# A change to a kernel

A Trainium2 kernel in raw Bass. Each change is traced through the code before it is run; then its result is given, and at the end why.

## The inputs

From the reference program:

~~~python
D_MODEL = 1024
BATCH = 1
SEQ = 256
DEPTH = 1
DEC_BATCH = 1
DEC_SEQ = 64
PAST_LEN = 512
CHUNK = 64
Q_BLOCK = 128
FOX_HD = 64
FOX_HEADS = (D_MODEL // 2) // FOX_HD
FOX_W = FOX_HEADS * FOX_HD
DIFF_HD = 64
DIFF_HEADS = (D_MODEL // 2) // (2 * DIFF_HD)
DIFF_W = DIFF_HEADS * 2 * DIFF_HD
MIX_WIDTH = FOX_W + DIFF_W
OFF_FQ = 0
OFF_FK = OFF_FQ + FOX_W
OFF_FV = OFF_FK + FOX_W
OFF_FF = OFF_FV + FOX_W
OFF_DQ = OFF_FF + FOX_HEADS
OFF_DK = OFF_DQ + DIFF_W
OFF_DV = OFF_DK + DIFF_W
IN_COLS = OFF_DV + DIFF_W
NUM_BUCKETS = 32
MAX_DISTANCE = 128
N_EXPERTS = 32
TOP_K = 4
D_FF = D_MODEL
SWIGLU_LIMIT = 7.0
SWIGLU_ALPHA = 1.702
PLE_DIM = 256
NORM_EPS = 1e-6
SUBLN_EPS = 1e-5
NEG_INF = -1e30
FORGET_BIAS_INIT = 2.0
kernel_name = "fox_diff_hybrid_moe_stream_step"
_drawn_inputs = setup_inputs
def setup_inputs(seed: int = 0) -> dict:
    key = jax.random.key(seed)
    ks = iter(jax.random.split(key, 40))
    f32 = jnp.float32
    def nrm(shape, scale=1.0):
        return jax.random.normal(next(ks), shape, f32) * scale
    inp = {}
    inp["x_prompt"] = nrm((BATCH, SEQ, D_MODEL))
    inp["x_sample"] = nrm((DEC_BATCH, DEC_SEQ, D_MODEL))
    inp["p_prompt"] = nrm((DEPTH, BATCH, SEQ, PLE_DIM))
    inp["p_sample"] = nrm((DEPTH, DEC_BATCH, DEC_SEQ, PLE_DIM))
    inp["cache_fox_k"] = nrm((DEPTH, DEC_BATCH, PAST_LEN, FOX_HEADS, FOX_HD))
    inp["cache_fox_v"] = nrm((DEPTH, DEC_BATCH, PAST_LEN, FOX_HEADS, FOX_HD))
    inp["cache_fox_logf"] = jax.nn.log_sigmoid(FORGET_BIAS_INIT + nrm((DEPTH, DEC_BATCH, PAST_LEN, FOX_HEADS)))
    inp["cache_diff_k"] = nrm((DEPTH, DEC_BATCH, PAST_LEN, DIFF_HEADS, 2, DIFF_HD))
    inp["cache_diff_v"] = nrm((DEPTH, DEC_BATCH, PAST_LEN, DIFF_HEADS, 2 * DIFF_HD))
    inp["g_mix"] = 1.0 + nrm((DEPTH, D_MODEL), 0.02)
    inp["w_in"] = nrm((DEPTH, D_MODEL, IN_COLS), D_MODEL ** -0.5)
    inp["b_forget"] = FORGET_BIAS_INIT + nrm((DEPTH, FOX_HEADS), 0.1)
    inp["diff_lambda"] = nrm((DEPTH, 4, DIFF_HD), 0.1)
    inp["diff_subln_g"] = 1.0 + nrm((DEPTH, 2 * DIFF_HD), 0.02)
    inp["rel_bias_table"] = nrm((NUM_BUCKETS, DIFF_HEADS), 0.1)
    inp["w_o"] = nrm((DEPTH, MIX_WIDTH, D_MODEL), MIX_WIDTH ** -0.5)
    inp["g_ffn"] = 1.0 + nrm((DEPTH, D_MODEL), 0.02)
    inp["w_router"] = nrm((DEPTH, D_MODEL, N_EXPERTS), D_MODEL ** -0.5)
    inp["b_router"] = nrm((DEPTH, N_EXPERTS), 0.01)
    inp["w_gate"] = nrm((DEPTH, N_EXPERTS, D_MODEL, D_FF), D_MODEL ** -0.5)
    inp["b_gate"] = nrm((DEPTH, N_EXPERTS, D_FF), 0.01)
    inp["w_up"] = nrm((DEPTH, N_EXPERTS, D_MODEL, D_FF), D_MODEL ** -0.5)
    inp["b_up"] = nrm((DEPTH, N_EXPERTS, D_FF), 0.01)
    inp["w_down"] = nrm((DEPTH, N_EXPERTS, D_FF, D_MODEL), D_FF ** -0.5)
    inp["b_down"] = nrm((DEPTH, N_EXPERTS, D_MODEL), 0.01)
    inp["g_ple"] = 1.0 + nrm((DEPTH, D_MODEL), 0.02)
    inp["w_ple_gate"] = nrm((DEPTH, D_MODEL, D_MODEL), D_MODEL ** -0.5)
    inp["w_ple_proj"] = nrm((DEPTH, PLE_DIM, D_MODEL), PLE_DIM ** -0.5)
    inp["g_final"] = 1.0 + nrm((D_MODEL,), 0.02)
    return inp
def setup_inputs(seed=0):
    import zlib
    import numpy as np
    out = dict(_drawn_inputs(seed))
    spreads = {}
    factors = {'b_gate': 8.0, 'b_up': 8.0, 'b_down': 8.0, 'g_ple': 44.966, 'g_final': 7.454}
    for name, (base, spread) in spreads.items():
        noise = np.random.default_rng([zlib.crc32(name.encode()), seed]).standard_normal(out[name].shape)
        drawn = base * np.exp(spread * noise) if base else spread * noise
        out[name] = jnp.asarray(drawn.astype(out[name].dtype))
    for name, factor in factors.items():
        out[name] = (out[name] * factor).astype(out[name].dtype)
    return out
~~~

## The kernel

This version passes the check below. Parts that the changes do not touch are left out, as marked.

~~~python
from contextlib import ExitStack
import itertools
import math
import numpy as np
import concourse.bass as bass
from concourse import mybir
F32 = mybir.dt.float32
BF16 = mybir.dt.bfloat16
I32 = mybir.dt.int32
U32 = mybir.dt.uint32
ALU = mybir.AluOpType
ACT = mybir.ActivationFunctionType
AXX = mybir.AxisListType.X
P = 128
D = 1024
DC = D // P
SEQ, DEC, PAST = 256, 64, 512
NTOK = SEQ + DEC
ROWS = [128, 128, 64]
COL = [64, 192, 0]
NT = 3
FH, HD = 8, 64
DH = 4
GW = 512
CHUNK = 64
OFF_FF = 3 * GW
NEG = -1e30
SCALE = 1.0 / math.sqrt(HD)
LAMBDA_INIT = 0.8 - 0.6 * math.exp(-0.3 * 0)
EPS, SUB_EPS = 1e-6, 1e-5
NE, TOPK = 32, 4
LIMIT, ALPHA = 7.0, 1.702
NB, MAXD = 32, 128
KEYS = PAST + NTOK
SLOTS = 64
RUNS = NTOK // SLOTS
EXTRA = NTOK * TOPK // (SLOTS + 1) + 1
STATIC = 4
DOUBLES = (6, 18)
ND = len(DOUBLES)
BASE = NE + ND
RIDERS = tuple(d + k + 1 for k, d in enumerate(DOUBLES))
ITEMS = BASE + EXTRA
COLS = ITEMS + 2
FAR = 4096
RING = 8
PPI = 6
GROUP = 4
LAST = (4, 5, 6, 7, 0, 1)
QC = 4
CHUNK_SLOTS = 8
SC = [(0, 128), (128, 384), (384, 960)]
SW = 960
BC = [(512, 640), (384, 640), (0, 576)]
BW = 640
def t5_ranges():
# ... lines 57 to 59 left out
    for rel in rels:
# ... lines 61 to 63 left out
        b = (nb if rel > 0 else 0) + (n if n < me else min(large, nb - 1))
        if out and out[-1][0] == b:
            out[-1][2] = rel
        else:
            out.append([b, rel, rel])
    return out, rels[0]
def build(nc, A, O):
    ctx = ExitStack()
    with ctx:
        def sb(name, shape, dt=F32):
            return ctx.enter_context(nc.sbuf_tensor(name, shape, dt))
        def sem(name):
            return ctx.enter_context(nc.semaphore(name))
        ps = ctx.enter_context(nc.psum_tensor("ps", [P, 8, 512], F32))
        psf = ps[:, :, :].rearrange("p b n -> p (b n)")
        ring = sb("ring", [P, RING, DC * 512])
        X = sb("X", [P, NT, D])
        H = sb("H", [P, NT, D])
        hT = sb("hT", [P, DC, NTOK])
        area = sb("area", [P, 9216])
        def piece4(slot):
            return ring[:, slot, :].rearrange("p (c n) -> p c n", c=QC)
        def piece(slot):
            return ring[:, slot, :].rearrange("p (c n) -> p c n", c=DC)
# ... lines 88 to 99 left out
        S = ring[:, 1, 0:4 * SW].rearrange("p (b n) -> p b n", b=4)
# ... lines 101 to 103 left out
        CT = ring[0:FH, 5, 3072:3072 + KEYS]
        a = 0
        def cut(n):
            nonlocal a
            a += n
            return area[:, a - n:a]
# ... lines 110 to 124 left out
        L = cut(NT * NE).rearrange("p (t n) -> p t n", t=NT)
# ... lines 126 to 147 left out
        prow = area[:, 9216 - NT * 256:9216].rearrange("p (t n) -> p t n", t=NT)
        assert a <= 9216 - NT * 256 and all(d % GROUP == GROUP - 2 for d in DOUBLES)
        ident = sb("ident", [P, P])
        below = sb("below", [P, P])
# ... lines 152 to 160 left out
        LF = sb("LF", [P, NT, FH])
        LC = sb("LC", [P, 4, FH])
# ... lines 163 to 203 left out
        yscr = nc.dram_tensor("expert_rows", [NTOK * TOPK * 2, GW], F32, kind="Internal").ap()
        cscr = nc.dram_tensor("running_logs", [FH, KEYS], F32, kind="Internal").ap()
        rvec = nc.dram_tensor("rel_vector", [DH, 768], F32, kind="Internal").ap()
        rscr = nc.dram_tensor("rel_by_distance", [DH, P, 769], F32, kind="Internal").ap()
# ... lines 208 to 217 left out
        hT_ps, hT_sb = sem("hT_ps"), sem("hT_sb")
        kc_ps, kc_sb = sem("kc_ps"), sem("kc_sb")
        ff_ps, zabs, lse, lf_ok = sem("ff_ps"), sem("zabs"), sem("lse"), sem("lf_ok")
        ct_ps, ct_sb = sem("ct_ps"), sem("ct_sb")
        u_ps, u_sb = sem("u_ps"), sem("u_sb")
        kr_ps, kr_sb = sem("kr_ps"), sem("kr_sb")
        s_ps, s_sb, exp_ok, prob_ok = sem("s_ps"), sem("s_sb"), sem("exp_ok"), sem("prob_ok")
        pt_ps, pt_sb, o_ps, o_sb = sem("pt_ps"), sem("pt_sb"), sem("o_ps"), sem("o_sb")
        sub_ss, sub_rstd, mixed_ok = sem("sub_ss"), sem("sub_rstd"), sem("mixed_ok")
        wo_ps, x1_ok = sem("wo_ps"), sem("x1_ok")
        hn_ps, hn_sb = sem("hn_ps"), sem("hn_sb")
        lg_ps, mask_ok, pos_ps, need_ps, top_ok, w_exp = sem("lg_ps"), sem("mask_ok"), sem("pos_ps"), sem("need_ps"), sem("top_ok"), sem("w_exp")
        y_out = sem("y_out")
        items_ok, scatter_turn = sem("items_ok"), sem("scatter_turn")
        wst = [sem(f"wst{i}") for i in range(RING)]
        piece_used = sem("piece_used")
        pick_ok, sel_ok, rows_ps, num_ps, rows_sb, rownum_ok = [sem(n) for n in ("pick_ok", "sel_ok", "rows_ps", "num_ps", "rows_sb", "rownum_ok")]
        tokT_ps, tok_ok, actT_ps, actT_ok = [sem(n) for n in ("tokT_ps", "tok_ok", "actT_ps", "actT_ok")]
        g_sb, sig_ok, up_sb, act_ok = sem("g_sb"), sem("sig_ok"), sem("up_sb"), sem("act_ok")
        lane_ps, tally_ps = sem("lane_ps"), sem("tally_ps")
        zero_ok, zero_out = sem("zero_ok"), sem("zero_out")
        pickw_ok, pickT_ps, pickT_sb, ret_ps = sem("pickw_ok"), sem("pickT_ps"), sem("pickT_sb"), sem("ret_ps")
        y_sb, rowi_ok, y_dma, yrow_free = sem("y_sb"), sem("rowi_ok"), sem("y_dma"), sem("yrow_free")
        pair_ok, need_ok, rank_ps, table_ps = sem("pair_ok"), sem("need_ok"), sem("rank_ps"), sem("table_ps")
        tail_in = [sem(f"tail_in{i}") for i in range(4)]
        yg = [[sem(f"yg{i}_{k}") for k in range(TOPK)] for i in range(NT)]
        x2_ok, pT_ps, pT_sb, pj_ps, pj_sb, gt_ps, tg_ok, x3_ok = [sem(n) for n in ("x2_ok", "pT_ps", "pT_sb", "pj_ps", "pj_sb", "gt_ps", "tg_ok", "x3_ok")]
        block = ctx.enter_context(nc.Block())
        OFF_D = OFF_FF + FH
        OFF = {(1, "q"): OFF_D, (1, "k"): OFF_D + GW, (1, "v"): OFF_D + 2 * GW, (0, "q"): 0, (0, "k"): GW, (0, "v"): 2 * GW}
        PRODUCTS = [(1, "q", 0), (1, "k", 0),
                    (1, "q", 1), (1, "k", 1), (1, "v", 0), (1, "v", 1), (1, "v", 2),
                    (1, "q", 2), (1, "k", 2),
                    (1, "q", 3), (1, "k", 3), (0, "v", 0),
                    (0, "q", 0), (0, "k", 0), (0, "v", 1),
                    (0, "v", 2), (0, "q", 1), (0, "k", 1),
                    (0, "q", 2), (0, "k", 2),
                    (0, "q", 3), (0, "k", 3)]
        BEFORE, EARLY = 2, 7
        FILL = [5, 2, 3, 3, 3, 2, 2, 0, 0]
        FILLED = [BEFORE + sum(FILL[:p]) for p in range(len(FILL) + 1)]
        assert FILLED[-1] == len(PRODUCTS)
        CHUNKS = [i for i, (x, kind, m) in enumerate(PRODUCTS) if kind != "v"]
        def product_bank(i):
            return (4, 7, 4, 7, 5, 6, 4)[i] if i < EARLY else 7
        def bank_before(i):
            return max([k for k in range(i) if product_bank(k) == product_bank(i)], default=None)
        def chunk(k):
            o = (k % CHUNK_SLOTS) * DC * P
            return chunks[:, o:o + DC * P].rearrange("p (c n) -> p c n", c=DC)
        def out_bank(i):
            return 6 + (i % 2 if i >= 8 else 0)
        def score_bank(u):
            return 2 * (u % 2)
        OUT_PRE = 10 * 16
        w_in = A["w_in"][0].rearrange("(c p) n -> p c n", p=P)
        w_o = A["w_o"][0].rearrange("(c p) n -> p c n", p=P)
        wexp = [A[n][0].rearrange("e (h p c) n -> e h p c n", h=2, c=QC) for n in ("w_gate", "w_up", "w_down")]
        UNITS = [(1, u // 2, u % 2) for u in range(8)] + [(0, h // 2, h % 2) for h in range(8)]
        OUTS = [(2 * i, 2 * i + 1) for i in range(DH)] + [(8 + h,) for h in range(FH)]
        OUT_OF = {u: i for i, us in enumerate(OUTS) for u in us}
        NU, NO = len(UNITS), len(OUTS)
        PAIRS = NU // 2
        def outs_of(p):
            return [i for i, us in enumerate(OUTS) if 0 <= p < PAIRS and us[0] // 2 == p]
        def lin(i, m, a=0):
            reg, c, step = i
            return c * m + a if reg is None else reg * (step * m) + (c * m + a)
        def item(i, d=0):
            return (i[0], i[1] + d, i[2])
        def at(c):
            return (None, c, 1)
        def slot_of(q):
            return q % RING
        def gate_bank(t):
            return (0, 2, 6)[t]
        def ple_bank(t):
            return (3, 6, 3)[t]
        FIRST = at(0)
        G_BANK, U_BANK, Y_BANK, ROWS_BANK, TOK_BANK, ACT_BANK, TAB_BANK, NUM_BANK = range(8)
        POS_BANKS, COUNT_BANK = (5, 5, 3), 4
        def down(tile, n):
            return tile[n * SLOTS:(n + 1) * SLOTS, :]
        @block.sync
        def _(sp):
            sp.dma_start(X[:, 0:2, :], A["x_prompt"][0].rearrange("(t p) n -> p t n", p=P)).then_inc(x_in, 16)
            sp.dma_start(X[0:DEC, 2, :], A["x_sample"][0]).then_inc(x_in, 16)
            for x, n in enumerate(("cache_fox_k", "cache_diff_k")):
                sp.dma_start(kcache[x], A[n].rearrange(RE[n], p=P)).then_inc(kc_in[x], 16)
            sp.dma_start(wff[:, :, :], w_in[:, :, OFF_FF:OFF_FF + FH]).then_inc(ff_in, 16)
            sp.dma_start(LC[:, :, :], A["cache_fox_logf"][0, 0].rearrange("(t p) h -> p t h", p=P)).then_inc(ff_in, 16)
            def load_chunk(k):
                x, kind, m = PRODUCTS[CHUNKS[k]]
                o = OFF[x, kind] + m * P
                sp.dma_start(chunk(k), w_in[:, :, o:o + P]).then_inc(wqk[k % CHUNK_SLOTS], 16)
            def load_values(x):
                sp.dma_start(wv, w_in[:, :, OFF[x, "v"]:OFF[x, "v"] + GW]).then_inc(wv_in, 16)
            for k in range(4):
                load_chunk(k)
            load_values(1)
            for k in range(4, CHUNK_SLOTS):
                load_chunk(k)
            for x, n in enumerate(("cache_fox_v", "cache_diff_v")):
                sp.dma_start(vcache[x], A[n].rearrange(RE[n], p=P)).then_inc(vc_in, 16)
            def load(e, s, slot):
                src = wexp[s // 2][bass.ds(e, 1), s % 2].rearrange("a p c n -> (a p) c n") if not isinstance(e, int) else wexp[s // 2][e, s % 2]
                sp.dma_start(piece4(slot), src).then_inc(wst[slot], 16)
            def load_logs(h):
                if h >= 2:
                    sp.wait_ge(s_sb, 2 * DH + h - 1)
                sp.dma_start(logs[:, h % 2, :], cscr[h:h + 1, :].to_broadcast([P, KEYS])).then_inc(logs_in[h % 2], 16)
            sp.wait_ge(ct_sb, 1)
            sp.dma_start(cscr[:, :], CT).then_inc(logs_out, 16)
            sp.wait_ge(logs_out, 16)
            load_logs(0)
            load_logs(1)
            sp.wait_ge(zero_ok, 1)
            sp.dma_start(yscr.rearrange("(p r) n -> p r n", p=P), zrow.unsqueeze(1).to_broadcast([P, NTOK * TOPK * 2 // P, GW])).then_inc(zero_out, 16)
            sp.wait_ge(u_ps, EARLY)
            load_values(0)
            for k in range(CHUNK_SLOTS, len(CHUNKS)):
                sp.wait_ge(u_ps, CHUNKS[k - CHUNK_SLOTS] + 1)
                load_chunk(k)
            for h in range(2, FH):
                load_logs(h)
            sp.wait_ge(u_ps, len(PRODUCTS))
            for h in range(2):
# ... lines 345 to 366 left out
            def loaded(i):
                return sp.value_load(loadtab[0:1, bass.ds(lin(i, 1), 1)], min_val=0, max_val=NE - 1)
            def load_all(ld):
                e = loaded(ld)
                for s in range(PPI):
                    sp.wait_ge(piece_used, lin(ld, PPI, s + 1 - RING))
                    load(e, s, slot_of(ld[1] * PPI + s))
# ... lines 374 to 384 left out
            def rows_back(t):
                r = ROWS[t]
                src = yscr[2 * t * P * TOPK:2 * (t * P + r) * TOPK, :].rearrange("(p k h) n -> p k (h n)", k=TOPK, h=2)
                sp.wait_ge(piece_used, nl * PPI + (t + 1))
                for k in range(TOPK):
                    sp.dma_start(Yg[t][0:r, k, :], src[:, k, :]).then_inc(yg[t][k], 16)
# ... lines 391 to 408 left out
            def link(ins):
                nonlocal n
                n += 1
                ins.then_inc(pool_seq, 1)
                pool.wait_ge(pool_seq, n)
            def tri(tile, base, width, op, fill):
                return g.affine_select(out=tile, in_=tile, compare_op=op, fill=fill, base=base,
                                       pattern=[[1, width]], channel_multiplier=-1)
# ... lines 417 to 427 left out
            def power(tile, width, scale, eps, src_sem, src_n, dst_sem):
                pool.wait_ge(src_sem, src_n)
                link(g.tensor_scalar(tile, tile, scale, eps, ALU.mult, ALU.add))
                g.tensor_tensor(tile, tile, half[0:tile.shape[0], 0:width], ALU.pow).then_inc(dst_sem, 1)
            def norm_power(k, t):
                power(ss[0:ROWS[t], k, t:t + 1], 1, 1.0 / D, EPS, sumsq, NT * k + t + 1, rstd_ok)
# ... lines 434 to 500 left out
        def _(act_e):
            s = nc.scalar
            n = 0
            def link(ins):
                nonlocal n
                n += 1
                ins.then_inc(act_seq, 1)
                act_e.wait_ge(act_seq, n)
# ... lines 509 to 512 left out
            def squares(k, t):
                r = ROWS[t]
                out = H[0:r, t, :] if k < 2 else Yg[t][0:r, k - 2, :]
                s.activation(out, X[0:r, t, :], ACT.Square, accum_out=ss[0:r, k, t:t + 1]).then_inc(sumsq, 1)
            def evac_T(k, gi):
                for j, c in enumerate((4, 5, 6, 7, 0, 1, 2, 3)):
                    act_e.wait_ge(hT_ps, DC * k + j + 1)
                    s.activation(hT[:, c, :], ps[:, c, 0:NTOK], ACT.Copy, scale=gT[:, 8 * gi + c:8 * gi + c + 1]).then_inc(hT_sb, 1)
            act_e.wait_ge(x_in, 32)
            for t in range(NT):
                squares(0, t)
            s.dma_start(bf[:, :], A["b_forget"].to_broadcast([P, FH])).then_inc(small_in, 16)
            s.dma_start(dlam, A["diff_lambda"].rearrange("a b c -> a (b c)").to_broadcast([P, 4 * HD])).then_inc(small_in, 16)
            s.dma_start(subg[:, :], A["diff_subln_g"].to_broadcast([P, P])).then_inc(small_in, 16)
            s.dma_start(br[:, :], A["b_router"].to_broadcast([P, NE])).then_inc(small_in, 16)
            s.dma_start(gE[:, :, :], A["g_ffn"][0].rearrange("(h p c) -> p h c", h=2, c=QC)).then_inc(small_in, 16)
            s.dma_start(wr[:, :, :], A["w_router"][0].rearrange("(c p) n -> p c n", p=P)).then_inc(small_in, 16)
            act_e.wait_ge(gT_sb, 1)
            evac_T(0, 0)
            act_e.wait_ge(zabs, 1)
            act_e.wait_ge(consts, 2)
            link(s.activation(z[:, 2, :], z[:, 1, :], ACT.Exp, scale=-1.0))
            s.activation(z[:, 3, :], z[:, 2, :], ACT.Ln, bias=ones[:, 0:1]).then_inc(lse, 1)
            def evac_product(i):
                x, kind, m = PRODUCTS[i]
                act_e.wait_ge(u_ps, i + 1)
                b = product_bank(i)
                if kind == "q":
                    ins = s.activation(qT[x][:, m, :], ps[:, b, 0:NTOK], ACT.Copy, scale=SCALE)
                elif kind == "k":
                    ins = s.activation(kT[x][:, m, PAST:KEYS], ps[:, b, 0:NTOK], ACT.Copy)
                elif m < 2:
                    ins = s.activation(vnew[x][:, m, :], ps[:, b, :], ACT.Copy)
                else:
                    for n in range(2):
                        ins = s.activation(vnew[x][0:DEC, m, n * 256:(n + 1) * 256], down(ps[:, b, 0:256], n), ACT.Copy)
                ins.then_inc(u_sb, 1)
            for i in range(BEFORE):
                evac_product(i)
            act_e.wait_ge(zabs, 2)
            s.activation(lam[:, 2:4], lam[:, 0:2], ACT.Exp).then_inc(lse, 1)
            def evac_PT(i):
                act_e.wait_ge(pt_ps, i + 1)
                if i >= 2:
                    act_e.wait_ge(o_ps, i - 1)
                s.activation(PTs[:, i % 2, 0:384], ps[:, 4, 0:384], ACT.Copy)
                s.activation(PTs[:, i % 2, 384:640], ps[:, 5, 0:256], ACT.Copy)
                s.activation(PTs[0:64, i % 2, 640:704], ps[0:64, 5, 256:320], ACT.Copy).then_inc(pt_sb, 1)
            def evac_O(i):
                act_e.wait_ge(o_ps, i + 1)
                w, c0 = (P, GW + i * P) if i < DH else (HD, (i - DH) * HD)
                for t in range(NT):
                    r = ROWS[t]
                    u = OUTS[i][0]
                    last = s.activation(H[0:r, t, c0:c0 + w], ps[0:r, out_bank(i), t * P:t * P + w], ACT.Copy,
                                        scale=ri[0:r, u, t:t + 1])
                last.then_inc(o_sb, 1)
            def exponents(u):
                act_e.wait_ge(s_sb, u + 1)
                for t in range(NT):
                    r = ROWS[t]
                    v = S[0:r, u % 4, SC[t][0]:SC[t][1]]
                    last = s.activation(v, v, ACT.Exp, bias=mx[0:r, u, t:t + 1], accum_out=rs[0:r, u, t:t + 1])
                last.then_inc(exp_ok, 1)
            for p in range(PAIRS + 1):
                fills = iter(range(FILLED[p], FILLED[p + 1]))
                outs = outs_of(p - 1)
                for i in itertools.islice(fills, 1):
                    evac_product(i)
                last = p == PAIRS - 1
                if p < PAIRS and not last:
                    exponents(2 * p)
                if not outs:
                    exponents(1)
                for j, o in enumerate(outs):
                    evac_PT(o)
                    if j == 0 and last:
                        exponents(2 * p)
                    if j == 0 and p < PAIRS:
                        exponents(2 * p + 1)
                    for i in itertools.islice(fills, 1):
                        evac_product(i)
                    evac_O(o)
                for i in fills:
                    evac_product(i)
            for j, c in enumerate((4, 5, 6, 7, 0, 1, 2, 3)):
                act_e.wait_ge(hT_ps, DC + j + 1)
                s.activation(hT[:, c, :], ps[:, c, 0:NTOK], ACT.Copy).then_inc(hT_sb, 1)
            for t in range(NT):
                act_e.wait_ge(x1_ok, 2 * (t + 1))
                squares(1, t)
            for t in range(NT):
                r = ROWS[t]
                act_e.wait_ge(top_ok, t + 1)
                s.activation(w4[0:r, t, :], top[0:r, t, 0:TOPK], ACT.Exp, bias=wsum[0:r, 0, t:t + 1],
                             accum_out=wsum[0:r, 1, t:t + 1]).then_inc(w_exp, 1)
            def token_rows(i):
                act_e.wait_ge(rows_ps, lin(i, 1, 1))
                s.activation(tok_rows, ps[:, ROWS_BANK, :], ACT.Copy).then_inc(rows_sb, 1)
            def gate_sigmoid(i):
                act_e.wait_ge(g_sb, lin(i, 1, 1))
                s.activation(sig, gate, ACT.Sigmoid, scale=ALPHA).then_inc(sig_ok, 1)
            def act_columns(i):
                act_e.wait_ge(actT_ps, lin(i, 1, 1))
                s.activation(actT.rearrange("p c n s -> p (c n s)"), ps[:, ACT_BANK, :], ACT.Copy).then_inc(actT_ok, 1)
            def down_rows(i):
                act_e.wait_ge(yrow_free, lin(i, 1, 1))
                s.activation(yrow, ps[:, Y_BANK, :], ACT.Copy).then_inc(y_sb, 1)
            def trip(i, ld=None):
                gate_sigmoid(i)
                token_rows(item(i, 1))
                act_columns(i)
                act_e.wait_ge(piece_used, lin(ld or i, PPI, 6))
                down_rows(i)
            def double(k):
                a, b = at(RIDERS[k] - 1), at(RIDERS[k])
                token_rows(b)
                gate_sigmoid(a)
                gate_sigmoid(b)
                act_columns(a)
                token_rows(item(b, 1))
                act_e.wait_ge(lane_ps, 3 * k + 3)
                down_rows(a)
                act_columns(b)
                act_e.wait_ge(piece_used, PPI * DOUBLES[k] + 6)
                down_rows(b)
            token_rows(FIRST)
            act_e.wait_ge(pT_ps, 1)
            act_e.wait_ge(tok_ok, 1)
            s.activation(pT[0], ps[:, ACT_BANK, 0:NTOK], ACT.Copy)
            s.activation(pT[1], ps[:, Y_BANK, 0:NTOK], ACT.Copy).then_inc(pT_sb, 1)
            trip(FIRST)
            act_e.wait_ge(items_ok, 1)
            nl = act_e.value_load(cnti[0:1, 0:1], min_val=NE - 1, max_val=NE + EXTRA - 1)
            n1 = nl + ND
            with act_e.Fori(0, DOUBLES[0] - 1) as j:
                trip((j, 1, 1))
            double(0)
            with act_e.Fori(DOUBLES[0], DOUBLES[1] - 1) as j:
                trip((j, 2, 1), (j, 1, 1))
            double(1)
            with act_e.Fori(DOUBLES[1], nl - 1) as j:
                trip((j, 3, 1), (j, 1, 1))
            def side_rows(t):
                act_e.wait_ge(pj_ps, t + 1)
                if t < 2:
                    ins = s.activation(ple[:, t, :], psf[:, ple_bank(t) * 512:(ple_bank(t) + 2) * 512], ACT.Copy)
                else:
                    for h in range(2):
                        ins = s.activation(ple[0:DEC, t, h * GW:(h + 1) * GW], down(ps[:, ple_bank(t), :], h), ACT.Copy)
                ins.then_inc(pj_sb, 1)
# ... lines 664 to 673 left out
            def evac_tile(t):
                r = ROWS[t]
                act_e.wait_ge(hT_ps, 2 * DC + t + 1)
                for c in range(DC):
                    ins = s.activation(hT[:, c, COL[t]:COL[t] + r], ps[:, 4 + c // 4, (c % 4) * P:(c % 4) * P + r],
                                       ACT.Copy, scale=gT[:, 16 + c:17 + c])
                ins.then_inc(hT_sb, 1)
# ... lines 681 to 684 left out
            for t in range(NT):
                r = ROWS[t]
                for h in range(2):
# ... lines 688 to 691 left out
                    s.activation(tsig[0:r, h * GW:(h + 1) * GW], src, ACT.Sigmoid, scale=ss[0:r, 2, t:t + 1] if t < 2 else 1.0).then_inc(tg_ok, 1)
                    if h == 0 and t + 1 < NT:
                        evac_tile(t + 1)
                act_e.wait_ge(x3_ok, t + 1)
                squares(3, t)
        @block.tensor
        def _(pe):
            T = nc.tensor
            def mm(out, lhsT, rhs, first, last):
                return T.matmul(out, lhsT, rhs, start=first, stop=last)
# ... lines 702 to 704 left out
            def rows_to_T(k, order, guard):
                for c in order:
                    guard(c)
                    for t in range(NT):
                        r = ROWS[t]
                        last = T.transpose(ps[:, c, COL[t]:COL[t] + r], H[0:r, t, c * P:(c + 1) * P], ident[0:r, 0:r])
                    last.then_inc(hT_ps, 1)
            def cached_keys(x, guard):
                pe.wait_ge(kc_in[x], 16)
                for m in range(4):
                    guard(m)
                    for t in range(4):
                        last = T.transpose(ps[:, 4 * x + m, t * P:(t + 1) * P], kcache[x][:, t, m * P:(m + 1) * P], ident[:, :])
                    last.then_inc(kc_ps, 1)
# ... lines 719 to 749 left out
            def project(i):
                x, kind, m = PRODUCTS[i]
                b = product_bank(i)
                if kind == "v":
                    pe.wait_ge(wv_in, 16 * (2 - x))
                else:
                    k = CHUNKS.index(i)
                    pe.wait_ge(wqk[k % CHUNK_SLOTS], 16 * (k // CHUNK_SLOTS + 1))
                if bank_before(i) is not None:
                    pe.wait_ge(u_sb, bank_before(i) + 1)
                elif b in (5, 6):
                    pe.wait_ge(ct_sb, 1)
                for c in range(DC):
                    if kind != "v":
                        last = mm(ps[:, b, 0:NTOK], chunk(k)[:, c, :], hT[:, c, :], c == 0, c == DC - 1)
                    elif m < 2:
                        last = mm(ps[:, b, :], hT[:, c, COL[m]:COL[m] + P], wv[:, c, :], c == 0, c == DC - 1)
                    else:
                        for n in range(2):
                            last = mm(down(ps[:, b, 0:256], n), hT[:, c, 0:DEC], wv[:, c, n * 256:(n + 1) * 256], c == 0, c == DC - 1)
                last.then_inc(u_ps, 1)
            pe.wait_ge(kc_sb, 8)
            for i in range(BEFORE):
                project(i)
            cumsums()
            def scores(p):
                x, m, hb = UNITS[2 * p]
                pe.wait_ge(u_sb, PRODUCTS.index((x, "k", m)) + 1)
                if p > 0:
                    pe.wait_ge(s_sb, 2 * p)
                parts = []
                for t in range(NT):
                    lo, hi = SC[t]
                    key0 = {0: PAST + DEC, 1: PAST + DEC, 2: 0}[t]
                    cuts = [lo] + ([512] if lo < 512 < hi else []) + [hi]
                    for a0, a1 in zip(cuts, cuts[1:]):
                        parts.append((t, a0, a1, key0 + a0 - lo))
                for n, (t, a0, a1, k0) in enumerate(parts):
                    r = ROWS[t]
                    for hb in range(2):
                        pb, o = 64 * hb, 512 * score_bank(hb)
                        last = mm(psf[0:r, o + a0:o + a1], qT[x][pb:pb + HD, m, COL[t]:COL[t] + r], kT[x][pb:pb + HD, m, k0:k0 + a1 - a0], True, True)
                        if n == len(parts) - 1:
                            last.then_inc(s_ps, 1)
            def transpose_probs(i):
                pe.wait_ge(prob_ok, i + 1)
                if i >= 1:
                    pe.wait_ge(pt_sb, i)
                B = S[:, OUTS[i][0] % 4, :]
                for j in range(3):
                    T.transpose(ps[:, 4, j * P:(j + 1) * P], B[:, j * P:(j + 1) * P], ident[:, :])
                for j in range(4):
                    T.transpose(ps[:, 5, j * DEC:(j + 1) * DEC], B[0:DEC, 384 + j * P:384 + (j + 1) * P], ident[0:DEC, 0:DEC])
                T.transpose(ps[0:DEC, 5, 4 * DEC:5 * DEC], B[0:DEC, 896:960], ident[0:DEC, 0:DEC]).then_inc(pt_ps, 1)
            def values(i):
                x, w, c0 = (1, P, i * P) if i < DH else (0, HD, (i - DH) * HD)
                pe.wait_ge(pt_sb, i + 1)
                b = out_bank(i)
                if i == 9:
                    pe.wait_ge(u_sb, len(PRODUCTS))
                elif i > 0:
                    pe.wait_ge(o_sb, i - 1 if i > 9 else i)
                PT = PTs[:, i % 2, :]
                mm(ps[:, b, 0:w], PT[:, 0:P], vnew[x][:, 0, c0:c0 + w], True, True)
                mm(ps[:, b, P:P + w], PT[:, P:2 * P], vnew[x][:, 0, c0:c0 + w], True, False)
                mm(ps[:, b, P:P + w], PT[:, 2 * P:3 * P], vnew[x][:, 1, c0:c0 + w], False, True)
                for j in range(4):
                    mm(ps[0:DEC, b, 2 * P:2 * P + w], PT[:, 384 + j * DEC:384 + (j + 1) * DEC], vcache[x][:, j, c0:c0 + w], j == 0, False)
                mm(ps[0:DEC, b, 2 * P:2 * P + w], PT[0:DEC, 640:704], vnew[x][0:DEC, 2, c0:c0 + w], False, True).then_inc(o_ps, 1)
            def new_key_rows():
                pe.wait_ge(u_sb, len(PRODUCTS))
                pe.wait_ge(s_sb, NU)
                for g8 in range(8):
                    x, m = g8 // 4, g8 % 4
                    if g8 >= 4:
                        pe.wait_ge(kr_sb, 2 * (g8 - 3))
                    for t in range(NT):
                        r = ROWS[t]
                        last = T.transpose(ps[0:r, g8 % 4, t * P:(t + 1) * P], kT[x][:, m, PAST + COL[t]:PAST + COL[t] + r], ident[:, :])
                    last.then_inc(kr_ps, 1)
            for p in range(PAIRS + 1):
                if p < PAIRS:
                    scores(p)
                if p == 1:
                    pe.wait_ge(u_sb, EARLY)
                    pe.wait_ge(ct_sb, 1)
                    pe.wait_ge(vc_in, 32)
                fills = iter(range(FILLED[p], FILLED[p + 1]))
                for i in itertools.islice(fills, 1):
                    project(i)
                for o in outs_of(p - 1):
                    transpose_probs(o)
                    for i in itertools.islice(fills, 1):
                        project(i)
                    values(o)
                for i in fills:
                    project(i)
                if p == PAIRS - 1:
                    new_key_rows()
            pe.wait_ge(o_sb, NO)
            pe.wait_ge(mixed_ok, 1)
            pe.wait_ge(kr_sb, 16)
            rows_to_T(1, (4, 5, 6, 7, 0, 1, 2, 3), lambda c: None)
            def project_out(t, h):
                r = ROWS[t]
                for c in range(DC):
                    last = mm(ps[0:r, 2 * t + h, :], hT[:, c, COL[t]:COL[t] + r], wout[h][:, c, :], c == 0, c == DC - 1)
                last.then_inc(wo_ps, 1)
            def project_out_sample():
                for c in range(DC):
                    for h in range(2):
                        last = mm(down(ps[:, 4, :], h), hT[:, c, 0:DEC], wout[h][:, c, :], c == 0, c == DC - 1)
                        if c == DC - 1:
                            last.then_inc(wo_ps, 1)
            def normed_to_T(t):
                r = ROWS[t]
                if t > 0:
                    pe.wait_ge(hn_sb, t)
                for c in range(DC):
                    pe.wait_ge(x1_ok, 2 * t + 1 + c // 4)
                    last = T.transpose(ps[:, 6 + c // 4, (c % 4) * P:(c % 4) * P + r], X[0:r, t, c * P:(c + 1) * P], ident[0:r, 0:r])
                last.then_inc(hn_ps, 1)
            def logits(t):
                r = ROWS[t]
                pe.wait_ge(hn_sb, t + 1)
                pe.wait_ge(x1_ok, t + 1)
                for c in range(DC):
                    last = mm(ps[0:r, t, 0:NE], hT[:, c, COL[t]:COL[t] + r], wr[:, c, :], c == 0, c == DC - 1)
                last.then_inc(lg_ps, 1)
            pe.wait_ge(hT_sb, 2 * DC)
            pe.wait_ge(wout_in, 32)
            project_out(0, 0)
            project_out(0, 1)
            project_out(1, 0)
            normed_to_T(0)
            project_out(1, 1)
            pe.wait_ge(small_in, 16 * 6)
            logits(0)
            normed_to_T(1)
            project_out_sample()
            logits(1)
            normed_to_T(2)
            logits(2)
            def positions(t, t2):
                r = ROWS[t]
                pe.wait_ge(mask_ok, t2 + 1)
                return mm(ps[0:r, POS_BANKS[t], t * NE:(t + 1) * NE], (ones if t2 < t else below)[0:ROWS[t2], 0:r], mask[0:ROWS[t2], t2, :], t2 == 0, t2 == t)
            def counts(t):
                r = ROWS[t]
                pe.wait_ge(mask_ok, t + 1)
                return mm(ps[:, COUNT_BANK, NT * NE:NT * NE + 1], mask4[0:r, t, :], ones[0:r, 0:1], t == 0, t == NT - 1)
            pe.wait_ge(x1_ok, 2 * NT)
            for t, t2 in ((0, 0), (1, 0), (1, 1), (2, 0), (2, 1)):
                positions(t, t2)
            for t in range(NT):
                pe.wait_ge(mask_ok, t + 1)
                if t == 2:
                    counts(0)
                    counts(1)
# ... lines 909 to 912 left out
            def gather(i):
                pe.wait_ge(pick_ok, lin(i, 1, 1))
                for t in range(NT):
                    r = ROWS[t]
                    for n in range(2):
                        last = mm(down(ps[:, ROWS_BANK, :], n), pick[0:r, t, :], H[0:r, t, n * GW:(n + 1) * GW], t == 0, t == NT - 1)
                last.then_inc(rows_ps, 1)
                for t in range(NT):
                    r = ROWS[t]
                    for n in range(2):
                        last = mm(down(ps[:, NUM_BANK, 0:1], n), pick[0:r, t, :], slotc[0:r, t:t + 1], t == 0, t == NT - 1)
                last.then_inc(num_ps, 1)
            def columns_of(rows, b):
                for c in range(QC):
                    last = T.transpose(ps[:, b, c * P:(c + 1) * P], rows[:, c::QC], ident[:, :])
                return last
            def tokens(i):
                pe.wait_ge(rows_sb, lin(i, 1, 1))
                columns_of(tok_rows, TOK_BANK).then_inc(tokT_ps, 1)
            def bias(r, b):
                for n in range(2):
                    mm(down(ps[:, b, :], n), sel, bparts[:, r, n * GW:(n + 1) * GW], True, False)
            def rows_of(ld, s, stat, b):
                w = piece4(slot_in(ld, s))
                for c in range(QC):
                    for n in range(2):
                        last = mm(down(ps[:, b, :], n), stat[:, c, s % 2, :], w[:, c, n * GW:(n + 1) * GW], False, s % 2 == 1 and c == QC - 1)
                return last
            def slot_in(ld, s):
                return LAST[s] if ld[2] == 1 and ld[0] is not None else slot_of(ld[1] * PPI + s)
            def wait_piece(ld, s):
                reg, c, step = ld
                if reg is None:
                    pe.wait_ge(wst[slot_in(ld, s)], 16 * ((c * PPI + s) // RING + 1))
                elif step == GROUP:
                    pe.wait_ge(wst[slot_in(ld, s)], reg * (16 * GROUP * PPI // RING) + 16 * ((c * PPI + s) // RING + 1))
                else:
                    pe.wait_ge(wst[LAST[s]], reg * 16 + 16 * (((NE - 2) * PPI + s) // RING + 1 + c - (NE - 2)))
            def product(ld, s, stat, b):
                wait_piece(ld, s)
                rows_of(ld, s, stat, b).then_inc(piece_used, 1)
# ... lines 954 to 1020 left out
            def side_columns():
                pe.wait_ge(tail_in[2], 32)
                for c in range(2):
                    for t in range(NT):
                        r = ROWS[t]
                        last = T.transpose(ps[:, (ACT_BANK, Y_BANK)[c], COL[t]:COL[t] + r], prow[0:r, t, c * P:(c + 1) * P], ident[0:r, 0:r])
                last.then_inc(pT_ps, 1)
            def tables():
                side_columns()
                pe.wait_ge(pair_ok, 1)
                mm(ps[0:1, TAB_BANK, 128:128 + EXTRA], eid, pairs, True, True)
                mm(ps[:, TAB_BANK, 160:160 + EXTRA], pair_of, pairs, True, True).then_inc(table_ps, 1)
# ... lines 1033 to 1061 left out
            def project_ple(t):
                r = ROWS[t]
                b = ple_bank(t)
                for c in range(2):
                    for h in range(2):
                        out = ps[0:r, b + h, :] if t < 2 else down(ps[:, b, :], h)
                        last = mm(out, pT[c][:, COL[t]:COL[t] + r], wproj[:, c, h * GW:(h + 1) * GW], c == 0, c == 1)
                last.then_inc(pj_ps, 1)
            def returned(t):
                r = ROWS[t]
                for h in range(2):
                    out = ps[:, (0, 6)[t] + h, :] if t < 2 else down(ps[:, Y_BANK, :], h)
                    last = mm(out, down(pickT, h)[:, COL[t]:COL[t] + r], down(yrow, h), True, True)
                last.then_inc(ret_ps, 1)
            def tile_to_T(t):
                r = ROWS[t]
                if t < 2:
                    pe.wait_ge(x2_ok, t + 1)
                else:
                    pe.wait_ge(rows_ok, 2 * NT + 1)
                rows = X[0:r, t, :] if t < 2 else rows2[0:r, :]
                for c in range(DC):
                    last = T.transpose(ps[:, 4 + c // 4, (c % 4) * P:(c % 4) * P + r], rows[:, c * P:(c + 1) * P], ident[0:r, 0:r])
                last.then_inc(hT_ps, 1)
# ... lines 1086 to 1119 left out
            for t in range(NT):
# ... lines 1121 to 1131 left out
                for h in range(2):
                    for c in range(DC):
                        last = mm(ps[0:r, gate_bank(t) + h, :], hT[:, c, COL[t]:COL[t] + r], wple[:, c, h * GW:(h + 1) * GW], c == 0, c == DC - 1)
                    last.then_inc(gt_ps, 1)
                    if h == 0 and t + 1 < NT:
                        tile_to_T(t + 1)
        @block.vector
        def _(dve):
            V = nc.vector
            n = 0
            def link(ins):
                nonlocal n
                n += 1
                ins.then_inc(dve_seq, 1)
                dve.wait_ge(dve_seq, n)
            def scaled_rows(k, t):
                r = ROWS[t]
                dve.wait_ge(rstd_ok, NT * k + t + 1)
                return V.tensor_scalar(H[0:r, t, :], X[0:r, t, :], ss[0:r, k, t:t + 1], None, ALU.mult)
# ... lines 1151 to 1184 left out
            def new_key_rows():
                for g8 in range(8):
                    x, m = g8 // 4, g8 % 4
                    dve.wait_ge(kr_ps, g8 + 1)
                    V.tensor_copy(krow[x][:, 0:2, m * P:(m + 1) * P],
                                  ps[:, g8 % 4, 0:2 * P].rearrange("p (t n) -> p t n", t=2)).then_inc(kr_sb, 1)
                    V.tensor_copy(krow[x][0:DEC, 2, m * P:(m + 1) * P], ps[0:DEC, g8 % 4, 2 * P:3 * P]).then_inc(kr_sb, 1)
            def scores(u):
                x, m, hb = UNITS[u]
                dve.wait_ge(s_ps, u + 1)
                if u >= 4:
                    dve.wait_ge(pt_ps, OUT_OF[u - 4] + 1)
                o = 512 * score_bank(u)
                h = u - 2 * DH
                if x == 0:
                    dve.wait_ge(logs_in[h % 2], 16 * (h // 2 + 1))
                for t in range(NT):
                    r = ROWS[t]
                    src, dst = psf[0:r, o + SC[t][0]:o + SC[t][1]], S[0:r, u % 4, SC[t][0]:SC[t][1]]
                    if x == 1:
                        ins = V.tensor_tensor(dst, src, relb[0:r, m, BC[t][0]:BC[t][1]], ALU.add)
                    else:
                        k0 = 0 if t == 2 else PAST + DEC
                        ins = V.scalar_tensor_tensor(dst, src, cq[0:r, t, h:h + 1], logs[0:r, h % 2, k0:k0 + SC[t][1] - SC[t][0]],
                                                     ALU.add, ALU.subtract)
                link(ins)
                if x == 0:
                    for t in range(NT):
                        r = ROWS[t]
                        own = S[0:r, u % 4, SC[t][1] - r:SC[t][1]]
                        ins = V.tensor_tensor(own, own, causal[0:r, PAST:PAST + r], ALU.add)
                    link(ins)
                for t in range(NT):
                    r = ROWS[t]
                    ins = V.tensor_reduce(mx[0:r, u, t:t + 1], S[0:r, u % 4, SC[t][0]:SC[t][1]], AXX, ALU.max)
                link(ins)
                for t in range(NT):
                    r = ROWS[t]
                    ins = V.tensor_scalar(mx[0:r, u, t:t + 1], mx[0:r, u, t:t + 1], -1.0, None, ALU.mult)
                ins.then_inc(s_sb, 1)
            def weights(i):
# ... lines 1226 to 1243 left out
                ins.then_inc(prob_ok, 1)
            for p in range(PAIRS):
                scores(2 * p)
                scores(2 * p + 1)
                for o in outs_of(p):
                    weights(o)
# ... lines 1250 to 1280 left out
            def add_out(t, h):
                r = ROWS[t]
                dve.wait_ge(wo_ps, 2 * t + h + 1)
                src = ps[0:r, 2 * t + h, :] if t < 2 else down(ps[:, 4, :], h)
                V.tensor_tensor(X[0:r, t, h * GW:(h + 1) * GW], src, X[0:r, t, h * GW:(h + 1) * GW], ALU.add).then_inc(x1_ok, 1)
            def normed_T(t):
                r = ROWS[t]
                dve.wait_ge(hn_ps, t + 1)
                V.tensor_tensor(hT[:, :, COL[t]:COL[t] + r], psf[:, 6 * 512:8 * 512].rearrange("p (c n) -> p c n", n=P)[:, :, 0:r],
                                gT[:, 8:16].unsqueeze(2).to_broadcast([P, DC, r]), ALU.mult).then_inc(hn_sb, 1)
# ... lines 1291 to 1339 left out
            def picks(i, e):
                V.tensor_copy(slotc, slotv[:, :, bass.ds(e, 1)].rearrange("p t a -> p (t a)"))
                for t in range(NT):
                    r = ROWS[t]
                    ins = V.tensor_scalar(pick[0:r, t, :], iota_s[0:r, :], posm[0:r, t, bass.ds(e, 1)], first[0:r, bass.ds(lin(i, 1), 1)],
                                          ALU.subtract, ALU.is_equal)
                ins.then_inc(pick_ok, 1)
            def selected(e):
                V.tensor_copy(sel, ident_e[:, bass.ds(e, 1)].to_broadcast([3 * NE, SLOTS])).then_inc(sel_ok, 1)
            def row_table(i):
                dve.wait_ge(num_ps, lin(i, 1, 1))
                V.tensor_scalar(rowtab[:, bass.ds(lin(i, 1), 1)], ps[:, NUM_BANK, 0:1], 2.0, far[:, 0:1], ALU.mult, ALU.add).then_inc(rownum_ok, 1)
            def token_columns(i, tokT=tokT):
                dve.wait_ge(tokT_ps, lin(i, 1, 1))
                g = gE[:, :, :].rearrange("p h c -> p c h").unsqueeze(3).to_broadcast([P, QC, 2, SLOTS])
                V.tensor_tensor(tokT, ps[:, TOK_BANK, :].rearrange("p (c n s) -> p c n s", c=QC, n=2), g, ALU.mult).then_inc(tok_ok, 1)
            def expert_of(i):
                return i[1] if i[0] is None and i[1] < STATIC else dve.value_load(itemtab[0:1, bass.ds(lin(i, 1), 1)], min_val=0, max_val=NE - 1)
            def gate_rows(i, b):
                V.tensor_scalar(gate, ps[:, b, :], LIMIT, None, ALU.min).then_inc(g_sb, 1)
                dve.wait_ge(sig_ok, lin(i, 1, 1))
                V.tensor_tensor(gate, gate, sig, ALU.mult)
            def act_rows(i, b):
                V.tensor_scalar(up, ps[:, b, :], LIMIT, -LIMIT, ALU.min, ALU.max).then_inc(up_sb, 1)
                dve.wait_ge(up_sb, lin(i, 1, 1))
                V.scalar_tensor_tensor(act, up, 1.0, gate, ALU.add, ALU.mult).then_inc(act_ok, 1)
            def row_numbers(i):
                dve.wait_ge(yrow_free, lin(i, 1, 1))
                V.tensor_copy(rowi[:, 0:1], rowtab[:, bass.ds(lin(i, 1), 1)]).then_inc(rowi_ok, 1)
            def trip(i, ld=None):
                ld = ld or i
                dve.wait_ge(piece_used, lin(ld, PPI, 2))
                gate_rows(i, G_BANK)
                dve.wait_ge(piece_used, lin(ld, PPI, 4))
                act_rows(i, U_BANK)
                row_table(item(i, 1))
                picks(item(i, 2), expert_of(item(i, 2)))
                selected(expert_of(item(i, 1)))
                token_columns(item(i, 1))
                row_numbers(i)
# ... lines 1380 to 1405 left out
            def exchange(place, e):
                V.tensor_scalar(swap, iota_e, float(place), None, ALU.is_equal)
                V.tensor_scalar(there, order, e, None, ALU.is_equal)
                V.tensor_scalar(moved[:, 0:1], order[:, place:place + 1], -1.0, e, ALU.mult, ALU.add)
                link(V.tensor_scalar(moved[:, 1:2], order[:, place:place + 1], e, None, ALU.subtract))
                link(V.scalar_tensor_tensor(here, swap, moved[:, 0:1], order, ALU.mult, ALU.add))
                link(V.scalar_tensor_tensor(order, there, moved[:, 1:2], here, ALU.mult, ALU.add))
# ... lines 1413 to 1492 left out
            def tlink(ins):
                nonlocal cnt_tail
                cnt_tail += 1
                ins.then_inc(dve_seq, 1)
                dve.wait_ge(dve_seq, n0 + cnt_tail)
            def combine(t):
                r = ROWS[t]
                for k in range(TOPK):
                    dve.wait_ge(yg[t][k], 16)
                    ins = V.scalar_tensor_tensor(X[0:r, t, :], Yg[t][0:r, k, :], w4[0:r, t, k:k + 1], X[0:r, t, :], ALU.mult, ALU.add)
                    if k < TOPK - 1:
                        tlink(ins)
                return ins
            def add_returned(t):
                r = ROWS[t]
                dve.wait_ge(ret_ps, t + 1)
                for h in range(2):
                    src = ps[0:r, (0, 6)[t] + h, :] if t < 2 else down(ps[:, Y_BANK, :], h)
                    ins = V.tensor_tensor(X[0:r, t, h * GW:(h + 1) * GW], src, X[0:r, t, h * GW:(h + 1) * GW], ALU.add)
                return ins
            def close(t):
                r = ROWS[t]
                dve.wait_ge(rstd_ok, 3 * NT + t + 1)
                V.scalar_tensor_tensor(H[0:r, t, :], X[0:r, t, :], ss[0:r, 3, t:t + 1], gfin[0:r, :], ALU.mult, ALU.mult).then_inc(rows_ok, 1)
# ... lines 1517 to 1539 left out
RE = {"cache_fox_k": "a b (t p) h d -> p (a b t) (h d)", "cache_fox_v": "a b (t p) h d -> p (a b t) (h d)",
      "cache_diff_k": "a b (t p) h m d -> p (a b t) (h m d)", "cache_diff_v": "a b (t p) h d -> p (a b t) (h d)"}
_INS = ["x_prompt", "x_sample", "p_prompt", "p_sample", "cache_fox_k", "cache_fox_v", "cache_fox_logf", "cache_diff_k",
# ... lines 1543 to 1545 left out
_OUTS = [("y_prompt", (1, SEQ, D)), ("y_sample", (1, DEC, D)),
# ... lines 1547 to 1550 left out
_SHAPES = {"fk": (FH, HD), "fv": (FH, HD), "dk": (DH, 2, HD), "dv": (DH, 2 * HD)}
def kernel(**inputs):
# ... lines 1553 to 1556 left out
    for name in _INS:
        arr = np.ascontiguousarray(inputs[name])
        arrays["in_" + name] = arr
        ins[name] = nc.dram_tensor("in_" + name, arr.shape, F32, kind="ExternalInput").ap()
    for name, shape in _OUTS:
        outs[name] = nc.dram_tensor("out_" + name, shape, F32, kind="ExternalOutput").ap()
# ... lines 1563 to 1572 left out
~~~

## The check

Each version is built for the chip and then run in the instruction-level simulator with its race detector on. The run must end, and the outputs must be finite and agree with the reference within bounds. A version can fail by a data race, a semaphore race, a deadlock, NaN or inf, wrong values, a read of memory that it has not written, or a refusal by the build. The simulator fills memory that was never written with NaN and refuses most reads of bytes that still belong to an earlier tile.

## Change 1, to the kernel above

~~~diff
--- before.py
+++ after.py
@@ -278,6 +278,7 @@
         OUT_OF = {u: i for i, us in enumerate(OUTS) for u in us}
         NU, NO = len(UNITS), len(OUTS)
         PAIRS = NU // 2
+        LAST_FILL = 8
         def outs_of(p):
             return [i for i, us in enumerate(OUTS) if 0 <= p < PAIRS and us[0] // 2 == p]
         def lin(i, m, a=0):
@@ -580,14 +581,14 @@
                 for i in itertools.islice(fills, 1):
                     evac_product(i)
                 last = p == PAIRS - 1
+                if last:
+                    exponents(2 * p)
                 if p < PAIRS and not last:
                     exponents(2 * p)
                 if not outs:
                     exponents(1)
                 for j, o in enumerate(outs):
                     evac_PT(o)
-                    if j == 0 and last:
-                        exponents(2 * p)
                     if j == 0 and p < PAIRS:
                         exponents(2 * p + 1)
                     for i in itertools.islice(fills, 1):
@@ -828,7 +829,7 @@
                         last = T.transpose(ps[0:r, g8 % 4, t * P:(t + 1) * P], kT[x][:, m, PAST + COL[t]:PAST + COL[t] + r], ident[:, :])
                     last.then_inc(kr_ps, 1)
             for p in range(PAIRS + 1):
-                if p < PAIRS:
+                if p < PAIRS - 1:
                     scores(p)
                 if p == 1:
                     pe.wait_ge(u_sb, EARLY)
@@ -842,6 +843,8 @@
                     for i in itertools.islice(fills, 1):
                         project(i)
                     values(o)
+                    if o == LAST_FILL:
+                        scores(PAIRS - 1)
                 for i in fills:
                     project(i)
                 if p == PAIRS - 1:
~~~

### Trace

1. The hunks, in order.
   - Hunk 1 adds the constant `LAST_FILL = 8`.
   - Hunk 2 (scalar queue) moves `exponents(2 * p)` of the last pair from after the first `evac_PT(o)` to before the `for j, o` loop. It touches `S`, `mx`, `rs`, `s_sb` and `exp_ok`.
   - Hunk 3 (tensor queue) stops `scores(p)` at `p < PAIRS - 1`.
   - Hunk 4 (tensor queue) issues `scores(PAIRS - 1)` after `values(o)` when `o == LAST_FILL`. It touches PSUM banks 0 to 3, `s_sb` and `s_ps`.

2. Numbers. `UNITS` has 16 entries, so `NU` = 16 and `PAIRS` = 8. `OUTS` has 4 double entries (0 to 3) and 8 single ones (4 to 11, with units 8 to 15). `outs_of(5)` = [6, 7], `outs_of(6)` = [8, 9] and `outs_of(7)` = [10, 11]. On the tensor queue, output 8 is therefore handled at p = 7, through `outs_of(p - 1)`. `FILL` sums to 20, `FILLED[7]` = `FILLED[8]` = 22, and no product is projected or evacuated at p = 7.

3. Does every pair still get its scores exactly once? p = 0 to 6 issue `scores(p)` at the top of the trip. Pair 7 is issued once, at p = 7 after `values(8)`. `LAST_FILL` is visible to the tensor closure, since it is defined in `build`. The count of `s_ps` stays at two per pair, 16 in all, because `last.then_inc(s_ps, 1)` fires for each `hb`. The set of work is complete.

4. Is the PSUM target of the late scores free? `score_bank(hb)` gives banks 0 and 2, and the 960 columns extend each into banks 1 and 3. `pe.wait_ge(s_sb, 2 * p)` with p = 7 asks for 14, so the vector engine has finished reading units 12 and 13. Probability transposes use banks 4 and 5, and values use 6 and 7. `new_key_rows()` writes banks 0 to 3 only after `pe.wait_ge(s_sb, NU)`. No bank conflict follows from the move.

5. Are the first trips of the scalar loop changed? At p = 0, `last` is False, `exponents(0)` runs, and `if not outs: exponents(1)` follows. At p = 4, `exponents(8)` runs, then `evac_PT(3)`, `exponents(9)`, `evac_O(3)`. At p = 6: `exponents(12)`, `evac_PT(6)`, `exponents(13)`, `evac_O(6)`, `evac_PT(7)`, `evac_O(7)`. These match the old order, and the tensor side still supplies their scores at the top of the trip.

6. State entering p = 7. The scalar queue has done `evac_PT(0)` to `evac_PT(7)`, each raising `pt_sb` by one, so `pt_sb` = 8. The tensor queue has issued scores for pairs 0 to 6, so `s_ps` = 14. The vector engine raises `s_sb` once per unit, so it can reach 14.

7. Scalar queue at p = 7: `outs` = [8, 9] and `last` is True. The first instruction group is now `exponents(14)`, which begins with `act_e.wait_ge(s_sb, u + 1)`, that is `s_sb` >= 15. The next, `evac_PT(8)`, stands behind it. Who raises `s_sb` to 15? Only the vector `scores(14)`, whose first wait is `dve.wait_ge(s_ps, u + 1)`, that is `s_ps` >= 15. That increment comes only from the tensor queue's `scores(7)`.

8. Tensor queue at p = 7: `transpose_probs(8)` needs `prob_ok` >= 9 and `pt_sb` >= 8. The latter is met, and the former depends on units up to 12, whose exponentials ran at p = 6 (the body of `weights` is partly left out). `values(8)` then begins with `pe.wait_ge(pt_sb, i + 1)`, that is `pt_sb` >= 9. The ninth increment is the `.then_inc(pt_sb, 1)` at the end of `evac_PT(8)`. `scores(7)` stands after `values(8)` on this queue.

9. Can a queue step past its blocked wait? The Trainium skill's PSUM page calls the ScalarE and VectorE queues strict FIFO, and its TensorE page grants only an early weight load, with matmuls in program order. So the ring closes: `evac_PT(8)` is behind `s_sb` >= 15; that needs `s_ps` >= 15; that needs `scores(7)`; that is behind `pt_sb` >= 9; that needs `evac_PT(8)`. In the old code `scores(7)` preceded the loop, and `evac_PT(8)` preceded `exponents(14)`. Either half kept the ring open, and both are gone.

10. Weighing. Nothing before p = 7 differs from the passing order, and the moved accesses showed no race or illegal operand. The ring depends on no timing, since every wait has a single source of increments. The forecast is a deadlock in the last pair's trip.

Verdict before the run: it deadlocks (chance of passing: 2 in 100).

### Result

The version deadlocked.

~~~text
DeadlockException: Deadlock detected!
simulate(): machine quiescent with 11 timeline(s) still parked — deadlock:
  Core 0: ACT waits for DVE, DVE waits for PE, PE waits for ACT.
  The program has branches, so an instruction said to be still to come may never run.
  Core 0: ACT is stuck at I-941 (Activation, kernel.py:576): s_sb (Sem151) is 14 and must be >= 15. DVE I-4992 (TensorScalarPtr, kernel.py:1226) would add 1, but comes 12 instructions after I-4977, where DVE is stuck; 1 more instruction would add to it.
  Core 0: DVE is stuck at I-4977 (EventSemaphore, just before kernel.py:1211): s_ps (Sem150) is 14 and must be >= 15. PE I-1839 (Matmult, kernel.py:702) would add 1, but comes 16 instructions after I-1822, where PE is stuck; 1 more instruction would add to it.
  Core 0: PE is stuck at I-1822 (EventSemaphore, just before kernel.py:702): pt_sb (Sem155) is 8 and must be >= 9. ACT I-948 (Activation, kernel.py:561) would add 1, but comes 6 instructions after I-941, where ACT is stuck; 3 more instructions would add to it.
  Core 0: SP is stuck at I-110 (DMACopy, kernel.py:350): kr_ps (Sem148) is 0 and must be >= 8. PE I-1865 (Matmult, kernel.py:829) would add 1, but comes 39 instructions after I-1822, where PE is stuck; 7 more instructions would add to it.
  Core 0: PL is stuck at I-618 (DMACopy, kernel.py:465): kr_sb (Sem149) is 0 and mus
~~~

## Trying a fix

Step 9's ring: ACT waits `s_sb` 14 of 15, DVE `s_ps` 14 of 15, PE `pt_sb` 8 of 9; SP trails, PL's line is cut. `scores(PAIRS - 1)` must precede `values(8)`; moving it there spares the earlier exponentials, which restoring hunk 2 would undo.

~~~diff
--- before.py
+++ after.py
@@ -843,7 +843,7 @@
                     for i in itertools.islice(fills, 1):
                         project(i)
-                    values(o)
                     if o == LAST_FILL:
                         scores(PAIRS - 1)
+                    values(o)
                 for i in fills:
                     project(i)
~~~

PE now raises `s_ps` to 16 before it waits for `pt_sb` 9, so `scores(14)` on DVE, `exponents(14)` and `evac_PT(8)` can follow in turn. The late scores still wait for `s_sb` 14 and use banks 0 to 3, apart from the transposes in 4 and 5. Semaphore counts and tiles are unchanged. The left-out body of `weights` is the remaining risk: it likely waits only for exponentials already done. A pass is expected. Chance of passing: 94 in 100.

The patched version passed the check.

The run confirms that the deadlock is cured in the simulator; the patched version was not run on a chip. "`scores(PAIRS - 1)` must precede `values(8)`" holds only while hunk 2 stands: moving `exponents(14)` back behind `evac_PT(8)` would also open the ring, though no run tried it. The patch gives up the place after `values(8)`. Its forecast guessed at the left-out `weights`, as it said.

## Why change 1 failed

The rule follows from the waits and the order of each queue: a wait can be met only by an instruction that is not itself held, directly or through other queues, behind that same wait. Before the change, the last scores stood at the top of their trip, ahead of the values.

A chip would hang too (not run): whatever the timing, the increment that each of the ring's three waits lacks stands behind another of them, and the Trainium skill's PSUM page gives strict FIFO queues and matmuls in program order.

The trace in hindsight. The trace's forecast was right. Step 9 decided it by closing the ring, and steps 7 and 8 supplied its three thresholds. Step 8 leaned on the left-out body of `weights` for `prob_ok`; the failing run settles that doubt, since PE was stuck at `pt_sb` and so had passed the `prob_ok` wait. Step 9's remark that either old half kept the ring open holds by reading. The patched version bears on the tensor half, since it passes with the scores ahead of `values(8)` and hunk 2 kept, though not at their old place; the scalar half was not run alone.

To carry over. When a change moves a producer later on its queue, or a consumer earlier on another, follow the waits placed ahead of the producer, through the other queues too and with values at that trip, and check that none of them needs work queued behind the consumer's wait.
